# A change to a kernel

A Trainium2 kernel in raw Bass. Each change is traced through the code before it is run; then its result is given, and at the end why.

## The inputs

From the reference program:

~~~python
D_MODEL = 1024
BATCH = 1
SEQ = 512
DEPTH = 2
A_HEADS = 4
A_DK = 128
A_DV = 128
A_KD = A_HEADS * A_DK
A_WIDTH = A_HEADS * A_DV
A_CHUNK = 64
B_Q_HEADS = 8
B_KV_HEADS = 2
B_HEAD_DIM = 64
B_WIDTH = B_Q_HEADS * B_HEAD_DIM
B_KV_WIDTH = B_KV_HEADS * B_HEAD_DIM
WINDOW = 128
ROPE_DIM = B_HEAD_DIM // 4
ROPE_THETA = 500000.0
AB_IN_WIDTH = 2 * A_KD + 2 * A_WIDTH + B_WIDTH + 2 * B_KV_WIDTH
AB_OUT_WIDTH = A_WIDTH + B_WIDTH
POOL_WINDOWS = (2, 4, 8, 16)
POOL_GROUPS = 4
POOL_GROUP = D_MODEL // POOL_GROUPS
D_FF = 2816
CONV_WIDTH = 3
N_EVEN = (DEPTH + 1) // 2
N_ODD = DEPTH // 2
ALPHA = (2.0 * DEPTH) ** 0.25
BETA = (8.0 * DEPTH) ** -0.25
LN_EPS = 1e-5
RMS_EPS = 1e-6
F32 = jnp.float32
GRID_W = 64
CTX_LEN = 256
N_EVEN_2 = (DEPTH + 1) // 2
N_ODD_2 = DEPTH // 2
EPS = 1e-6
RWKV_HEAD = 64
RWKV_HEADS = (3 * D_MODEL // 4) // RWKV_HEAD
RWKV_W = RWKV_HEADS * RWKV_HEAD
LORA_W = 64
LORA_A = 64
FOUR_GROUPS = 4
FOUR_W = D_MODEL - RWKV_W
MIX_W = RWKV_W + FOUR_W
def setup_inputs(seed=0):
    out = dict(first_inputs(seed))
    for name, value in second_inputs(seed + 1).items():
        if name != "x":
            out[name + "_2"] = value
    return out
def setup_inputs(seed=0):
    import zlib
    import numpy as np
    out = dict(_drawn_inputs(seed))
    spreads = {}
    factors = {'hgrn_norm_g': 8.0,
     'attn_sinks': 8.0,
     'pool_scale': 8.0,
     'ffn_conv_b': 7.052,
     'ev_w2_2': 5.269,
     'ev_lnx_b_2': 4.407}
    for name, (base, spread) in spreads.items():
        noise = np.random.default_rng([zlib.crc32(name.encode()), seed]).standard_normal(out[name].shape)
        drawn = base * np.exp(spread * noise) if base else spread * noise
        out[name] = __import__('jax').numpy.asarray(drawn.astype(out[name].dtype))
    for name, factor in factors.items():
        out[name] = (out[name] * factor).astype(out[name].dtype)
    return out
~~~

## The kernel

This version passes the check below. Parts that the changes do not touch are left out, as marked.

~~~python
from contextlib import ExitStack
import math
import numpy as np
import concourse.bass as bass
from concourse import mybir
F32 = mybir.dt.float32
I32 = mybir.dt.int32
ALU = mybir.AluOpType
ACT = mybir.ActivationFunctionType
AX = mybir.AxisListType
P = 128
D = 1024
DT = D // P
T = 512
TC = 256
TA = T + TC
# ... lines 17 to 131 left out
PE, DVE, ACTE, POOL = "pe_done", "dve_done", "act_done", "pool_done"
# ... lines 133 to 144 left out
        self.ps = ctx.enter_context(nc.psum_tensor("ps", [P, 8, 512], F32))
# ... lines 146 to 352 left out
def first_h_act(k):
    a, m = k.nc.scalar, k.MOD[0]
    for kk in range(DT):
        a.wait_ge(*k.when("first in", kk))
        a.wait_ge(*k.when("first scale", kk))
        a.activation(k.H[:, kk, 0:T], k.XA[:, kk, :], ACT.Identity, bias=m[:, kk, :], scale=k.sc[:, 0, kk:kk + 1])\
# ... lines 359 to 364 left out
def first_mm_pe(k):
    pe = k.nc.tensor
    for kk in range(DT):
        pe.wait_ge(*(k.when("first in", kk) if kk else k.when("first weights in")))
        pe.wait_ge(*k.when("first h", kk))
        for n in range(8):
            mm = pe.matmul(k.ps[:, n, :], k.W8[:, kk, n * P:(n + 1) * P], k.H[:, kk, 0:T], start=(kk == 0), stop=(kk == DT - 1))
# ... lines 372 to 393 left out
def rows_dve(k, st, name, gate, sq, between, bank=lambda n: n % 4):
# ... lines 395 to 492 left out
def norm_out_act(k, st, order):
    a = k.nc.scalar
    ga, ba, gh, bh = (k.sc[:, j, :] for j in range(1, 5))
    for kk in order:
        a.wait_ge(*k.when(st, "normal", kk))
        a.activation(k.H[:, kk, 0:T], k.R[:, kk, :], ACT.Identity, bias=bh[:, kk:kk + 1], scale=gh[:, kk:kk + 1])\
# ... lines 499 to 505 left out
def right_block(k, e, s, i0=0, i1=4):
    return k.H[:, 2 * i0 + e:2 * i1:2, s * HALF:(s + 1) * HALF]
# ... lines 508 to 510 left out
    bank, s = PRODUCT_AT[j]
    return k.ps[:, 4 * (n % 2) + bank, s * HALF:(s + 1) * HALF]
def left_sums_dve(k, l, n):
    v, A, S = k.nc.vector, left_blocks(k, l, n), k.LS[n % 2]
# ... lines 515 to 538 left out
        A, S, R = left_blocks(k, l, n), k.LS[n % 2], k.RS4
# ... lines 540 to 654 left out
    A, S = down_left(k, l, it)
# ... lines 656 to 695 left out
        A, S = down_left(k, l, it)
# ... lines 697 to 844 left out
def ab_tile_pe(k, tile, bank, depth=range(DT)):
# ... lines 846 to 849 left out
    for kk in depth:
        mm = pe.matmul(k.ps[:, bank, :], wv[:, kk, (i % 2) * P:(i % 2 + 1) * P], k.H[:, kk, 0:T], start=(kk == 0), stop=(kk == DT - 1))
# ... lines 852 to 860 left out
def window_values_pe(k, bank):
    pe, g = k.nc.tensor, k.slab("ab_in", 2)
    wv = k.slab_view("ab_in", 2, DT, 2 * P)
    for t in range(4):
        for kk in range(DT):
            mm = pe.matmul(k.ps[:, bank, t * P:(t + 1) * P], k.H[:, kk, t * P:(t + 1) * P], wv[:, kk, P:2 * P], start=(kk == 0), stop=(kk == DT - 1))
# ... lines 867 to 872 left out
def values_pe(k, s, t):
# ... lines 874 to 878 left out
    for kk in range(DT):
        mm = pe.matmul(k.ps[:, 4 + t, 0:256], k.H[:, kk, t * P:(t + 1) * P], wv[:, kk, :], start=(kk == 0), stop=(kk == DT - 1))
# ... lines 881 to 1043 left out
        rows, bank = slice(64 * r, 64 * r + 64), 4 + 2 * r
# ... lines 1045 to 1050 left out
    S = k.SM[b % 2]
# ... lines 1052 to 1057 left out
        bank = 4 + 2 * r
# ... lines 1059 to 1066 left out
        rows, bank = slice(64 * r, 64 * r + 64), 4 + 2 * r
# ... lines 1068 to 1076 left out
    S = k.SM[b % 2]
# ... lines 1078 to 1096 left out
    S, st = k.SM[b % 2], k.stats[:, b % 2, :, :]
# ... lines 1098 to 1115 left out
        bank = 4 + 2 * r
# ... lines 1117 to 1120 left out
def block_out_act(k, b):
    a = k.nc.scalar
    for r in range(2):
        rows, bank = slice(64 * r, 64 * r + 64), 4 + 2 * r
        a.wait_ge(*k.when("attention mm", b, r))
        at = T + (b % 2) * P
        a.copy(k.H[rows, b // 2:DT:2, at:at + P], k.ps[rows, bank, :].rearrange("p (j t) -> p j t", j=4))\
# ... lines 1128 to 1227 left out
def gated_dve(k):
# ... lines 1229 to 1233 left out
    for h in range(AH):
        v.wait_ge(*k.when("gated rstd", h))
        v.tensor_tensor(k.H[:, h, 0:T], k.E[1][:, h, :], k.B[:, h, :], ALU.mult).then_inc(*k.says(DVE, "mixed", h))
def mixer1_pe(k):
    pe = k.nc.tensor
    for j, bank in enumerate((0, 1, 4, 5)):
# ... lines 1240 to 1392 left out
def ab_out_pe(k):
    pe, st = k.nc.tensor, ("norm", 0, 0)
    sums = rows_hook(k, st, "ab_out", k.sq, DT)
    def product(n, kk, bank, start, stop):
        wv = k.slab_view("ab_out", n // 2, DT, 2 * P)
        rhs = k.H[:, kk, 0:T].rearrange("p (a t) -> p a t", a=2) if kk < 4 else k.H[:, 2 * kk - 8:2 * kk - 6, T:TA]
# ... lines 1399 to 1556 left out
def context_norm_dve(k):
# ... lines 1558 to 1560 left out
    for j in range(2):
        hs = slice(4 * j, 4 * j + 4)
        v.tensor_tensor(k.H[:, hs, 0:TC], k.XC[:, hs, :], over_two(k.xsq[:, 4, :], 4), ALU.mult).then_inc(*k.says(DVE, "context normal", j))
def context_h_act(k):
    a = k.nc.scalar
    for kk in range(DT):
        a.wait_ge(*k.when("context normal", kk // 4))
        h = k.H[:, kk, 0:TC]
# ... lines 1569 to 1574 left out
def pre_norm_dve(k, layer, X):
    v, st = k.nc.vector, ("pre", layer)
    v.wait_ge(*k.when(st, "rstd"))
    for kk in range(DT):
        v.tensor_tensor(k.H[:, kk, TC:TA], X[:, kk, :], k.ln_c[:], ALU.mult).then_inc(*k.says(DVE, st, "normal", kk))
def pre_norm_act(k, layer):
# ... lines 1581 to 1583 left out
    for kk in range(DT):
        a.wait_ge(*k.when(st, "normal", kk))
        h = k.H[:, kk, TC:TA]
# ... lines 1587 to 1629 left out
def out_rstd_act(k, st, parts, bank=OUT_BANK):
# ... lines 1631 to 1668 left out
def even_out_part_pe(k, n, b, depth, start, stop, bank=None):
    g, (t0, tn) = n // 2, ALL[b]
    wv = k.slab_view("ev_out", g, DT, 2 * P)
    bank = 2 * (n % 2) + b if bank is None else bank
# ... lines 1673 to 1715 left out
def even_out_dve(k):
# ... lines 1717 to 1721 left out
    out_rows_dve(k, EVEN_POST, "ev_out", k.H, ALL, (k.sc[:, 0, :], k.sc[:, 5, :]))
    v.wait_ge(*k.when("latents in", 0))
    rows_added_dve(k, EVEN_POST, k.H[:, :, TC:TA], k.XA)
# ... lines 1725 to 1742 left out
def late_context_dve(k):
# ... lines 1744 to 1747 left out
    for j in range(2):
        hs = slice(4 * j, 4 * j + 4)
        c = k.H[:, hs, 0:TC]
# ... lines 1751 to 1762 left out
def late_context_h_act(k):
# ... lines 1764 to 1766 left out
    for kk in range(DT):
        a.wait_ge(*k.when("late context normal", kk // 4))
        h = k.H[:, kk, 0:TC]
# ... lines 1770 to 1774 left out
def late_context_normal_dve(k):
    v = k.nc.vector
    v.wait_ge(*k.when("late context rstd"))
    for j in range(2):
        hs = slice(4 * j, 4 * j + 4)
        v.tensor_tensor(k.H[:, hs, 0:TC], k.XC[:, hs, :], over_two(k.ln_mu[:, 0:TC], 4), ALU.mult).then_inc(*k.says(DVE, "late context normal", j))
def odd_out_dve(k):
    post_gates_dve(k, 1, 5, 0)
    out_rows_dve(k, ODD_POST, "od_out", k.H, [(0, T)], (k.sc[:, 5, :],), ODD_BANKS)
    k.nc.vector.wait_ge(*k.when("latents in", 1))
    rows_added_dve(k, ODD_POST, k.H[:, :, 0:T], k.XA)
# ... lines 1786 to 1829 left out
def tile_pe(k, tile, bank):
# ... lines 1831 to 1834 left out
    for b, (t0, tn) in enumerate(((0, TC), (TC, T))):
        for kk in range(DT):
            mm = pe.matmul(k.ps[:, bank + b, 0:tn], wv[:, kk, (i % 2) * P:(i % 2 + 1) * P], k.H[:, kk, t0:t0 + tn],
# ... lines 1838 to 1845 left out
def lead_part(k, tile, bank, a, n, kk):
# ... lines 1847 to 1849 left out
    return k.nc.tensor.matmul(k.ps[:, bank + n, 0:tn], wv[:, kk, a * P:(a + 1) * P], k.H[:, kk, t0:t0 + tn], start=(kk == 0), stop=(kk == DT - 1))
# ... lines 1851 to 2135 left out
        for bank, keys, side in ((2 * (n % 2), k.A, 0), (2 * (n % 2) + 1, k.F, 1)):
# ... lines 2137 to 2269 left out
        .then_inc(*k.says(DVE, "inverse turned", p))
    for h in range(2):
        q = quarter(h, 0)
        v.transpose(k.TC[q, :], k.XT[q, 0:1024]).then_inc(*k.says(DVE, "inverse back", p, h))
def spread_act(k, p):
    a = k.nc.scalar
    if p == 0:
        a.wait_ge(*k.when("rwkv ready"))
    a.wait_ge(*k.when("inverse turned", p))
    lanes = k.GT[:].rearrange("p (t s) -> p s t", s=SLOTS)
    for b in (1, 0):
        a.mul(k.TT[:, :, 32 * b + 1:32 * b + 32], lanes[:, 0:NU, :], k.r("half32", b, 1)).then_inc(*k.says(ACTE, "spread", p, b))
def combine_pe(k, p):
    pe = k.nc.tensor
    back = k.TC[:].rearrange("p (c s) -> p c s", s=SLOTS)
    pe.wait_ge(*k.when("inverse back", p, 1))
    pe.wait_ge(*(k.when("head variance read", p - 1) if p else k.when("four gate", 1)))
    for u in range(NU):
        for h in range(2):
            mm = pe.matmul(k.ps[half(h), u // 16, (u % 16) * 32:(u % 16 + 1) * 32], k.SC[half(h), u, 0, :], back[half(h), :, u], start=True, stop=True)
        if u == 15:
            mm.then_inc(*k.says(PE, "half product", p, 0))
    mm.then_inc(*k.says(PE, "half product", p, 1))
    pe.wait_ge(*k.when("spread", p, 1))
    pe.wait_ge(*(k.when("key squares", p + 1) if p + 1 < RT else k.when("head gate", p)))
    for u in range(NU):
        if u % 15 == 0:
            pe.wait_ge(*k.when("half product kept", p, u // 15))
        for h in range(2):
            mm = pe.matmul(k.ps[half(h), 2 + u // 16, (u % 16) * 32:(u % 16 + 1) * 32],
                           k.ZH[half(h), 32 * u:32 * u + 64], k.TT[half(h), u, 32:64], start=True, stop=True)
        if u == 15:
            mm.then_inc(*k.says(PE, "corner", p, 0))
    mm.then_inc(*k.says(PE, "corner", p, 1))
def combine_act(k, p):
    a = k.nc.scalar
    for n, (u0, un) in enumerate(((0, 16), (16, 8))):
        a.wait_ge(*k.when("half product", p, n))
        a.mul(k.ZH[:, 32 * u0:32 * (u0 + un)], k.ps[:, n, 0:32 * un], k.r("half32", 1, 1)).then_inc(*k.says(ACTE, "half product kept", p, n))
    for n, (u0, un) in enumerate(((0, 16), (16, 8))):
        a.wait_ge(*k.when("corner", p, n))
        for h in range(2):
            q = quarter(h, 0)
            ins = a.copy(k.TT[q, u0:u0 + un, 32:64], k.ps[q, 2 + n, 0:32 * un].rearrange("p (u t) -> p u t", t=32))
            ins.then_inc(*k.says(ACTE, "corner kept", p, n, h))
        k.mark(ACTE, "corner kept", p, n)
def chain_bank(d, c, what):
    x = c % 2
    return 2 * d + {"rhs": x, "solved": 1 - x, "state": x}[what]
def chunk_ps(k, h, d, c):
    return k.ps[half(h), 4 + 2 * d + c // 8, (c % 8) * CK:(c % 8 + 1) * CK]
def out_values_pe(k, p, d, c):
    if c:
        k.nc.tensor.wait_ge(*k.when("chunk out", p, d, c - 1))
    for h in range(2):
        mm = k.nc.tensor.matmul(chunk_ps(k, h, d, c), k.VT[half(1 - h), d, c, :], k.SC[half(1 - h), NK * d + c, 3, :], start=True, stop=False)
    mm.then_inc(*k.says(PE, "out values", p, d, c))
def out_pe(k, p, d, c):
    pe, u = k.nc.tensor, NK * d + c
    pe.wait_ge(*k.when("out values", p, d, c))
    if c:
        for h in range(2):
            pe.matmul(chunk_ps(k, h, d, c), k.SC[half(h), u - 1, 2, :], k.AR[p % 2][half(h), d, c, 1, :], start=False, stop=False)
    for h in range(2):
        mm = pe.matmul(chunk_ps(k, h, d, c), k.SC[half(h), u, 0, :], k.SC[half(h), u, 1, :], start=False, stop=True)
    mm.then_inc(*k.says(PE, "chunk out", p, d, c))
def rhs_values_pe(k, p, d, c):
    for h in range(2):
        mm = k.nc.tensor.matmul(k.ps[half(h), chain_bank(d, c, "rhs"), 0:CK], k.SC[half(1 - h), NK * d + c, 2, :], k.VT[half(1 - h), d, c, :],
                                start=True, stop=(c == 0))
    mm.then_inc(*k.says(PE, "rhs values", p, d, c))
    if c == 0:
        k.mark(PE, "rhs", p, d, 0)
def state_values_pe(k, p, d, c):
    for h in range(2):
        mm = k.nc.tensor.matmul(k.ps[half(h), chain_bank(d, c, "state"), CK:2 * CK], k.TOK[half(1 - h), NK * d + c, 0, :], k.VT[half(1 - h), d, c, :],
                                start=True, stop=False)
    mm.then_inc(*k.says(PE, "state values", p, d, c))
def state_kept_pe(k, p, d, c):
    k.nc.tensor.wait_ge(*k.when("state values", p, d, c))
# ... lines 2350 to 2357 stand in the diff
    for d in range(2):
        rhs_values_pe(k, p, d, 0)
    for c in range(NK):
        if c:
            for d in range(2):
                if d == 0:
                    pe.wait_ge(*k.when("rhs values", p, 1, c))
                pe.wait_ge(*k.when("state", p, d, c))
                for h in range(2):
                    mm = pe.matmul(k.ps[half(h), chain_bank(d, c, "rhs"), 0:CK], k.AR[p % 2][half(h), d, c, 0, :], k.SC[half(h), NK * d + c - 1, 2, :],
                                   start=False, stop=True)
                mm.then_inc(*k.says(PE, "rhs", p, d, c))
        if c == 1:
            pe.wait_ge(*(k.when("mixed", "r", p + 1) if p + 1 < RT else k.when("early out kept", 0)))
            out_values_pe(k, p, 0, 0)
        elif c:
            out_values_pe(k, p, 1, c - 1)
            out_pe(k, p, 0, c - 1)
        for d in range(2):
            pe.wait_ge(*k.when("rhs kept", p, d, c))
            for h in range(2):
                mm = pe.matmul(k.ps[half(h), chain_bank(d, c, "solved"), 2 * CK:3 * CK], k.TT[half(h), NK * d + c, :], k.PB[half(h), d, :], start=True, stop=True)
            mm.then_inc(*k.says(PE, "solved", p, d, c))
            if c + 1 < NK:
                state_values_pe(k, p, d, c)
        if 0 < c < NK - 1:
            for d in range(2):
                state_kept_pe(k, p, d, c)
        if c == 1:
            out_pe(k, p, 0, 0)
            if p + 1 < RT:
                pe.wait_ge(*k.when("mixed", "v", p + 1))
            out_values_pe(k, p, 1, 0)
        if c + 1 < NK:
            for d in range(2):
                if c == 0:
                    pe.wait_ge(*k.when("state values", p, d, c))
                pe.wait_ge(*k.when("solved kept", p, d, c))
                for h in range(2):
                    mm = pe.matmul(k.ps[half(h), chain_bank(d, c, "state"), CK:2 * CK], k.TOK[half(h), NK * d + c, 1, :], k.SC[half(h), NK * d + c, 0, :],
                                   start=False, stop=True)
                mm.then_inc(*k.says(PE, "state mm", p, d, c + 1))
            rhs_values_pe(k, p, 0, c + 1)
        if c:
            out_pe(k, p, 1, c - 1)
        if c + 1 < NK:
            rhs_values_pe(k, p, 1, c + 1)
        if c:
            out_values_pe(k, p, 0, c)
    out_values_pe(k, p, 1, NK - 1)
    for d in range(2):
        pe.wait_ge(*k.when("solved kept", p, d, NK - 1))
        out_pe(k, p, d, NK - 1)
def walk_act(k, p):
    a = k.nc.scalar
    for c in range(NK):
        for d in range(2):
            a.wait_ge(*k.when("rhs", p, d, c))
            a.copy(k.PB[:, d, :], k.ps[:, chain_bank(d, c, "rhs"), 0:CK]).then_inc(*k.says(ACTE, "rhs kept", p, d, c))
        for d in range(2):
            a.wait_ge(*k.when("solved", p, d, c))
            a.copy(k.SC[:, NK * d + c, 0, :], k.ps[:, chain_bank(d, c, "solved"), 2 * CK:3 * CK]).then_inc(*k.says(ACTE, "solved kept", p, d, c))
        for d in range(2):
            if c + 1 < NK:
                a.wait_ge(*k.when("state mm", p, d, c + 1))
                a.mul(k.SC[:, NK * d + c, 2, :], k.ps[:, chain_bank(d, c, "state"), CK:2 * CK], k.EC[:, p % 2, d, c:c + 1])\
                    .then_inc(*k.says(ACTE, "state", p, d, c + 1))
def out_added_dve(k, p):
    v, O = k.nc.vector, k.O[:, p, :]
    v.wait_ge(*k.when("chunk out", p, 0, NK - 1))
    settled(k, v.tensor_tensor(O, O, flat_ps(k, 4, TA), ALU.add))
    v.wait_ge(*k.when("chunk out", p, 1, NK - 1))
    for to, at in TOKENS[1]:
        ins = v.tensor_tensor(O[:, at], O[:, at], flat_ps(k, 6, TA)[:, to], ALU.add)
        ins.then_inc(*k.says(DVE, "out added", p, to.start))
    k.mark(DVE, "out added", p)
def head_mean_pe(k, p):
    pe = k.nc.tensor
    pe.wait_ge(*k.when("out added", p))
    if p + 1 < RT:
# ... lines 2438 to 2446 left out
    a, bank, to = k.nc.scalar, 2 if p == RT - 1 else 0, gate_home(k, p)
# ... lines 2448 to 2622 left out
def fold_right(k, what):
    first, w, t0 = FOLD_PART[what]
    B = {(e, s): k.H[:, e:DT:2, t0 + s * w:t0 + (s + 1) * w] for e in range(2) for s in range(2)}
    return B, (k.RA if what == "k" else k.RL)
def fold_left_dve(k, m):
    v, (A, S) = k.nc.vector, fold_left(k, m)
# ... lines 2629 to 2645 left out
    pe, what, (A, S) = k.nc.tensor, FOLDS[m][0], fold_left(k, m)
# ... lines 2647 to 2706 left out
def odd_queries_pe(k):
# ... lines 2708 to 2711 left out
    for kk in range(DT):
        pe.wait_ge(*k.when(("pre", 1), "h", kk))
        for a in range(2):
            mm = pe.matmul(k.ps[:, 3 + a, :], wv[:, kk, a * P:(a + 1) * P], k.H[:, kk, TC:TA], start=(kk == 0), stop=(kk == DT - 1))
# ... lines 2716 to 2787 left out
def value_unit_pe(k, u):
# ... lines 2789 to 2796 left out
    for kk in range(DT):
        mm = pe.matmul(k.ps[:, 3 + 4 * (u % 2), 0:256], k.H[:, kk, t * P:(t + 1) * P], wv[:, kk, :], start=(kk == 0), stop=(kk == DT - 1))
# ... lines 2799 to 2845 left out
        b.bank = 4 * n
# ... lines 2847 to 2870 left out
    ps = flat_ps(k, b.bank, TA).rearrange("p (c t) -> p c t", t=P)
# ... lines 2872 to 3023 left out
def lay_memory(k):
# ... lines 3025 to 3028 left out
    k.H = k.at("H", [P, DT, TA])
# ... lines 3030 to 3047 left out
    k.down_sq = k.H[:, :, TC:TA]
# ... lines 3049 to 3056 left out
    k.S = k.at("S", [P, NCH - 1, AH, P])
# ... lines 3058 to 3088 left out
    k.TC = k.at("TC", [P, 32 * SLOTS], xa + 4 * NK * CK)
# ... lines 3090 to 3330 left out
~~~

## The check

Each version is built for the chip and then run in the instruction-level simulator with its race detector on. The run must end, and the outputs must be finite and agree with the reference within bounds. A version can fail by a data race, a semaphore race, a deadlock, NaN or inf, wrong values, a read of memory that it has not written, or a refusal by the build. The simulator fills memory that was never written with NaN and refuses most reads of bytes that still belong to an earlier tile. The race detector takes semaphore waits and drains, with what follows from them, as order. Queue order serves between TensorE's matmuls and transposes, except in the row-tile case below; on another engine it does not order a compute instruction's write after an earlier compute instruction's read, whatever the distance. It also counts as data races, when nothing orders them, two engines on one PSUM bank and 32-partition quadrant, reads included; two matmuls from different row tiles of one tiling mode into one bank and quadrant; and two Pool instructions in which different Q7 cores both read or both write the same 16 partitions, the cores being counted from each operand's start partition. A wait on an engine's compute instruction covers its earlier compute instructions. Most reads of SBUF or PSUM bytes last written under another tensor's name are refused, padding included.

## Change 1, to the kernel above

~~~diff
--- before.py
+++ after.py
@@ -2350,8 +2350,10 @@
     for h in range(2):
         k.nc.tensor.matmul(k.ps[half(h), chain_bank(d, c, "state"), CK:2 * CK], k.r("ident64")[half(h), :], k.SC[half(h), NK * d + c - 1, 2, :],
                            start=False, stop=False)
+WALK_IDLE = 7
 def walk_pe(k, p):
     pe = k.nc.tensor
+    pe.matmul(k.ps[:, WALK_IDLE, :], k.H[:, 0, 0:P], k.H[:, 0, TC:TA], start=True, stop=True)
     pe.wait_ge(*k.when("corner kept", p, 1))
     pe.wait_ge(*k.when("values back", p))
     pe.wait_ge(*k.when("by token", p, 5))
~~~

### Trace

1. The diff in order.
 - Hunk line 1: a new module constant `WALK_IDLE = 7`, used as a PSUM bank number.
 - Hunk line 2: one matmul at the top of `walk_pe(k, p)`, ahead of its three waits. It reads `k.H[:, 0, 0:P]` (128x128) and `k.H[:, 0, TC:TA]` (128x512), and writes `k.ps[:, 7, :]`, 128 partitions x 512 columns. It has `start=True, stop=True`, no wait of its own and no `then_inc`.

2. Shape and legality. `TC:TA` is 256:768, so N = 512 fp32 outputs, 2 KiB, exactly one bank. The stationary operand has 128 columns, both operands span 128 partitions of SBUF, and the target is PSUM. `ps` has 8 banks, so index 7 is in range. Nothing here gives the build a reason to refuse.

3. Semaphores. No increment is added and no wait moves. The waits on "corner kept", "values back" and "by token" keep their counts. No deadlock and no semaphore race come from this line.

4. Is bank 7 idle, as the name claims? `chunk_ps` returns bank `4 + 2 * d + c // 8`. The combine loop covers `NU` = 24 units (16 + 8) and units are `NK * d + c` over two directions, so NK = 12. For d = 0, c = 0..7 uses bank 4 and c = 8..11 bank 5. For d = 1, c = 0..7 uses bank 6 and c = 8..11 bank 7, columns 0:256. Bank 7 is therefore a working bank of the walk.

5. Does the extra write spoil the walk's own sums? The first walk write to bank 7 is `out_values_pe(k, p, 1, 8)`, with `start=True`, issued after the added matmul on the same queue. It clears the bits and overwrites; c = 9..11 do likewise. The Trainium skill states that MATMULs start and complete in program order. The stray product is replaced wherever the walk's output is read, so this part closes for values.

6. What of the previous pass's bank 7? `out_added_dve` reads `flat_ps(k, 6, TA)`, which is banks 6 and 7, on VectorE. `head_mean_pe(k, p)` waits "out added" for p on TensorE. `combine_pe(k, p)` also waits "head variance read" of p - 1, which comes after that mean. These reads are ordered before the next walk, so this hazard closes.

7. What else sits in banks 4 to 7 when walk p begins? In the walk, at c = 1, `pe.wait_ge(*(k.when("mixed", "r", p + 1) ...))` precedes `out_values_pe(k, p, 0, 0)`, the first write to banks 4 and 5. Later in the same trip `pe.wait_ge(*k.when("mixed", "v", p + 1))` precedes `out_values_pe(k, p, 1, 0)`, the first write to banks 6 and 7. These waits guard the next pass's r and v products until they have been read out. `tile_pe` shows the layout: 256 context tokens in `bank`, 512 latent tokens in `bank + 1`. A v product starting at bank 6 fills all 512 columns of bank 7.

8. Could the v product be issued only after the added matmul? `walk_pe` contains no projection matmul, yet it waits "mixed v" of p + 1 in trip c = 1. If the product were issued after the walk, that wait would never be met. It is issued before `walk_pe(p)`, hence before the added matmul.

9. Is its reader ordered before the added matmul? At p = 0 the earlier printed TensorE waits are "inverse back", "spread", "half product kept", "key squares" of p + 1, and whatever precedes them. None names "mixed v" of p + 1; the named wait comes only inside trip c = 1. The order of the mixing work on its engine is left out, so an implied order cannot be excluded. On the printed lines, the reader of bank 7 may still be pending or running when the matmul writes it. The Trainium skill on PSUM says two engines on one bank and quadrant collide, and different engines need a semaphore between them. Here the write covers all four quadrants.

10. H operands. `tile_pe` reads `k.H` for each pass's projections, so H holds data at p = 0. In the last pass, whether H's bytes have been reused is decided by lines left out; this comes later than step 9 anyway.

11. Weighing. Shapes, accumulation flags and the previous pass's reads close. What remains is an unguarded full-bank write to bank 7 ahead of the "mixed v" wait, against the mixing read at p = 0. If the read came late it would also see wrong v values, but the detector should report the unordered pair first. The forecast is a data race, with doubt only over an unseen implied order.

Verdict before the run: it fails with a data race (chance of passing: 14 in 100).

### Result

The version failed with a data race.

~~~text
PsumBankConflict: PSUM bank conflict (core 0): PE WRITE(ps) and the earlier DVE READ(ps) both use PSUM bank 7, partitions 0-31, and nothing orders them: the earlier instruction is DVE instruction #1781 and engine PE is only synchronized with DVE instructions through #1765.
Prior Instruction I-14116 : DVE TensorScalarPtr wait:S[dve_done]>=1588 out=[dt.float32@queries_values_133_set+1024:[[1536, 128], [1, 448]]] in=[dt.float32@ps_set+3648:[[4096, 128], [1, 448]], dt.float32@MUX_121_set+95:[[140, 128], [1, 1]], dt.float32@queries_values_133_set+1024:[[1536, 128], [1, 448]]] op0=AluOpType.mult reverse0=False op1=AluOpType.add reverse1=False apply_transpose=False is_tensor_scalar_addr=False is_scalar_tensor_tensor=True is_tensor_tensor_scan=False negate_second_output=False  update:S[dve_done]++1
Current Instruction I-4103 :  PE Matmult out=[dt.float32@ps_set+3584:[[4096, 128], [1, 512]]] in=[dt.float32@H_52_set+256:[[6144, 128], [1, 512]], dt.float32@H_52_set:[[6144, 128], [1, 128]]] start_tensor_calc=True stop_tensor_calc=True tile_size=(128, 128) tile_position=(0, 0) 
~~~

## Trying a fix

Step 9 found this fault: "PE WRITE(ps)" is the added matmul I-4103, and ps_set+3648 is bank 7 from column 64, read by I-14116, DVE #1781, while PE is ordered only through #1765. The repair needs a bank already released: bank 0, after the three waits, where `rhs_values_pe(k, p, 0, 0)` writes next.

~~~diff
--- before.py
+++ after.py
@@ -2351,11 +2351,11 @@
         k.nc.tensor.matmul(k.ps[half(h), chain_bank(d, c, "state"), CK:2 * CK], k.r("ident64")[half(h), :], k.SC[half(h), NK * d + c - 1, 2, :],
                            start=False, stop=False)
-WALK_IDLE = 7
+WALK_IDLE = 0
 def walk_pe(k, p):
     pe = k.nc.tensor
-    pe.matmul(k.ps[:, WALK_IDLE, :], k.H[:, 0, 0:P], k.H[:, 0, TC:TA], start=True, stop=True)
     pe.wait_ge(*k.when("corner kept", p, 1))
     pe.wait_ge(*k.when("values back", p))
     pe.wait_ge(*k.when("by token", p, 5))
+    pe.matmul(k.ps[:, WALK_IDLE, :], k.H[:, 0, 0:P], k.H[:, 0, TC:TA], start=True, stop=True)
     for d in range(2):
         rhs_values_pe(k, p, d, 0)
~~~

The next matmuls already write bank 0 in all four quadrants behind the same waits, so readers on other engines are ordered for both. The walk's `start=True` matmuls replace the stray sums in the columns it reads, and no count changes. The remaining risk is the read of `k.H` in the last pass, where left-out lines may have reused or be writing those bytes. The bank fault came first and could have hidden that. A pass is likelier than not. Chance of passing: 72 in 100.

The patched version passed the check.

The pass confirms bank 0 after the three waits, and meets no fault over `k.H`; nothing was run on a chip. The patch cures the fault, but the move likely adds unneeded order: `combine_pe` already waits for both "half product kept" counts. It gives up issuing the matmul ahead of the waits. "The repair needs a bank already released" is too narrow: ordering the write after bank 7's reader would also do.

## Why change 1 failed

The check's rule decides: two engines on one PSUM bank and quadrant need an order, reads included. Before the change, the "mixed", "v" wait in trip c = 1 likely protected this reader, as the walk wrote bank 7 only after it.

A run on a chip could go wrong (not tried): the Trainium skill's PSUM page says overlapping accesses raise `PSUM_COLLISION` and colliding readers mostly get wrong data. Even without overlap, a late read would get the stray product.

The trace in hindsight. The forecast was right. Step 9 decided it, and step 4 had shown that bank 7 is in use. Step 9's list of printed TensorE waits is incomplete: at p = 0 `combine_pe` also waits for "four gate", between "inverse back" and "spread". Steps 7 to 9 rested partly on left-out lines: that the v product starts at bank 6, where it is issued, and which DVE instructions the earlier PE waits cover. The result settles the last of these for the reader it names, but prints no pass, so step 9's choice of p = 0 stays unconfirmed. Step 10's doubt about H was not settled by the failure; the patched version reads the same H operands, though after the three waits, and passed.

To carry over. When an instruction that writes a PSUM bank is added ahead of a function's waits, find the last read or write by each other engine in that bank and the quadrants written, and check that the order the writing engine already has, by its waits and what follows from them, covers it. A bank unused at the start of a routine may still hold an earlier product that a later wait in that routine protects.
